# A change to a kernel

A Trainium2 kernel in Tile. Each change is traced through the code before it is run; then its result is given, and at the end why.

## The inputs

From the reference program:

~~~python
D_MODEL = 1024
BATCH = 1
SEQ = 128
DEPTH = 2
DEC_BATCH = 1
DEC_SEQ = 256
PAST_LEN = 128
GRID_W = 64
CHUNK = 128
N_GROUPS_A = 4
D_A = D_MODEL
N_HEADS = 8
HEAD_DIM = D_MODEL // (2 * N_HEADS)
V_DIM = 2 * HEAD_DIM
ATTN_W = N_HEADS * V_DIM
D_FF = ((8 * D_MODEL // 3 + 127) // 128) * 128
IN_W = 2 * D_A + 3 * ATTN_W + 2 * D_MODEL
N_MOD = 9
ROPE_THETA = 10000.0
Q_BLOCK = 128
EPS = 1e-6
kernel_name = 'hybrid_dit_gmlp_diffattn_step'
_first_inputs = setup_inputs
_narrow_inputs = setup_inputs
~~~

The reference program's inputs, by name, type and shape:

~~~text
x_prompt: float32 [1, 128, 1024]
x_sample: float32 [1, 256, 1024]
cache_k: float32 [1, 2, 128, 8, 128]
cache_v: float32 [1, 2, 128, 8, 128]
c: float32 [1, 1024]
c_ctx: float32 [1024]
w_mod: float32 [2, 1024, 9216]
b_mod: float32 [2, 9216]
g_norm: float32 [2, 3, 1024]
ffn1_w13: float32 [2, 1024, 5632]
ffn1_w2: float32 [2, 2816, 1024]
w_in: float32 [2, 1024, 7168]
sgu_gain: float32 [2, 1024]
w_spatial: float32 [2, 4, 128, 128]
b_spatial: float32 [2, 4, 128]
lam: float32 [2, 4, 64]
subln_gain: float32 [2, 128]
w_branch_a: float32 [2, 1024, 1024]
w_branch_b: float32 [2, 1024, 1024]
w_out: float32 [2, 1024, 1024]
ffn2_w13: float32 [2, 1024, 5632]
ffn2_w2: float32 [2, 2816, 1024]
g_final: float32 [1024]
~~~

## The kernel

This version passes the check below. Parts that the changes do not touch are left out, as marked.

~~~python
import math
from contextlib import ExitStack
import concourse.bass as bass
import concourse.tile as tile
from concourse import mybir
from concourse.masks import make_identity
from concourse._compat import with_exitstack
F32 = mybir.dt.float32
F32R = mybir.dt.float32r
AF = mybir.ActivationFunctionType
ALU = mybir.AluOpType
AX = mybir.AxisListType
P = 128
# ... lines 14 to 20 stand in the diff
GRID_W = 64
# ... lines 22 to 30 stand in the diff
    tc: tile.TileContext,
    a: dict,
):
    nc = tc.nc
    T, V, S, G = nc.tensor, nc.vector, nc.scalar, nc.gpsimd
    cp = ctx.enter_context(tc.tile_pool(name="cp", bufs=1))
    sp = ctx.enter_context(tc.tile_pool(name="sp", bufs=1))
    pp = ctx.enter_context(tc.tile_pool(name="pp", bufs=1, space=bass.MemoryType.PSUM))
    def ps_mm():
        return pp.tile([P, 512], F32, tag="mm", name="mm", bufs=4)
    def tmp(w=NT):
        return sp.tile([P, w], F32, tag="t", name="t", bufs=4)
    def tiny(w, tag="y"):
        return sp.tile([P, w], F32, tag=tag, name=tag, bufs=6)
    ident = cp.tile([P, P], F32, name="ident")
    ones = cp.tile([P, P], F32, name="ones")
    epst = cp.tile([P, 1], F32, name="epst")
    nhalf = cp.tile([P, 4], F32, name="nhalf")
    cos_t = cp.tile([P, 256], F32, name="cos_t")
    sin_t = cp.tile([P, 256], F32, name="sin_t")
    cond = cp.tile([P, KD, 2], F32, name="cond")
    scond = cp.tile([P, KD, 32], F32, name="scond")
    bmod = cp.tile([P, DEPTH, 9, KD], F32, name="bmod")
    gnorm = cp.tile([P, DEPTH, 3, KD], F32, name="gnorm")
    sgain = cp.tile([P, DEPTH, KD], F32, name="sgain")
    sublng = cp.tile([P, DEPTH], F32, name="sublng")
    gfin = cp.tile([P, KD], F32, name="gfin")
    neglam = cp.tile([P, DEPTH], F32, name="neglam")
    modT = cp.tile([P, DEPTH, 9, KD, 2], F32, name="modT")
    amod = cp.tile([P, 3, KD, 2], F32, name="amod")
    x = cp.tile([P, KD, NT], F32, name="x")
    h_hi = cp.tile([P, KD, NT], F32R, name="h_hi")
    h_lo = cp.tile([P, KD, NT], F32R, name="h_lo")
    def slot(i, shape, dt=F32):
        return sp.tile(shape, dt, tag=f"S{i}", name=f"S{i}")
# ... lines 66 to 68 left out
    class Job:
        def __init__(self, keys, gen, mods=(), pre=None):
            self.first = len(chunks)
            chunks.extend(keys)
            self.n = len(keys)
            self.gen = gen
            self.mods = mods
            jobs.append(self)
    raw_of = {}
# ... lines 78 to 83 stand in the diff
        def see(key):
            if key not in seen:
                seen.add(key)
                order.append(key)
        for j in jobs:
            for m in j.mods:
                see(m)
            if j.n:
                lim = min(len(chunks), j.first + max(j.n, 1) + W_BUFS - 1)
                if j.n > W_BUFS:
                    lim = min(len(chunks), j.first + W_BUFS)
                while upto < lim:
                    see(chunks[upto][:-1])
                    upto += 1
                while upto < min(len(chunks), j.first + j.n + W_BUFS - 1):
                    see(chunks[upto][:-1])
                    upto += 1
    def dram_of(key):
        ap = a[key[0]]
        for i in key[1:]:
            ap = ap[i]
        return ap
    def load_next():
        while st["loaded"] < len(order) and st["loaded"] < st["done"] + RAW_BUFS:
            key = order[st["loaded"]]
            t = sp.tile([P, 2048], F32, tag="raw", name="raw", bufs=RAW_BUFS)
            nc.sync.dma_start(out=t, in_=dram_of(key))
            raw_of[key] = t
# ... lines 112 to 118 stand in the diff
        while st["split"] <= c:
            i = st["split"]
            key = chunks[i]
            half = key[-1]
            raw = raw_of[key[:-1]][:, half * 1024:(half + 1) * 1024]
            hi = sp.tile([P, 1024], F32R, tag="whi", name="whi", bufs=W_BUFS)
            lo = sp.tile([P, 1024], F32R, tag="wlo", name="wlo", bufs=W_BUFS)
            S.activation(out=hi, in_=raw, func=AF.Copy)
            V.tensor_tensor(out=lo, in0=raw, in1=hi.bitcast(F32), op=ALU.subtract)
            split_of[i] = (hi, lo)
            st["split"] += 1
            if half == 1:
                pair_done(key[:-1])
    def w_get(c):
        split_upto(c + W_BUFS - 1)
        return split_of.pop(c)
    bg = []
    def run_bg(n=1):
        for _ in range(n):
            if bg:
                bg.pop(0)()
    def step():
        while True:
# ... lines 142 to 154 left out
    def fill(n):
        for _ in range(n):
            if not step():
                return
    def run_until(job_index):
        while st["job"] < job_index or (st["job"] == job_index and st["cur"] is not None):
            if not step():
                return
    def mm3(ps, w_hi, w_lo, r_hi, r_lo, first, last):
        T.matmul(ps, lhsT=w_hi, rhs=r_hi, start=first, stop=False)
        T.matmul(ps, lhsT=w_lo, rhs=r_hi, start=False, stop=False)
        T.matmul(ps, lhsT=w_hi, rhs=r_lo, start=False, stop=last)
    def col_job(key, rhs, evac):
        def gen(c):
            hi, lo = w_get(c)
            ps = ps_mm()
            r_hi, r_lo = rhs()
            for kt in range(KD):
                sl = slice(kt * P, (kt + 1) * P)
                mm3(ps[:, :NT], hi[:, sl], lo[:, sl], r_hi[:, kt, :], r_lo[:, kt, :], kt == 0, kt == KD - 1)
                yield
            evac(ps[:, :NT])
        Job([key], gen)
    def group_job(keys, rhs, evacs, make):
        def gen(c):
# ... lines 180 to 184 left out
            for kt in range(KD):
# ... lines 186 to 189 left out
                sl = slice(kt * P, (kt + 1) * P)
# ... lines 191 to 196 left out
    def tokmajor_job(keys, lhs, evac, mods=None):
        state = {}
        def mk(i):
            def gen(c):
# ... lines 201 to 204 left out
                for k2 in range(2):
                    kt = 2 * i + k2
                    sl = slice(k2 * 512, (k2 + 1) * 512)
                    for j in range(3):
                        ts_ = slice(j * P, (j + 1) * P)
                        ps = state["ps"][j]
                        first, last = kt == 0, kt == KD - 1
                        T.matmul(ps, lhsT=l_hi[:, kt, ts_], rhs=hi[:, sl], start=first, stop=False)
                        T.matmul(ps, lhsT=l_hi[:, kt, ts_], rhs=lo[:, sl], start=False, stop=False)
                        T.matmul(ps, lhsT=l_lo[:, kt, ts_], rhs=hi[:, sl], start=False, stop=last)
                        if j == 0:
                            yield
                        elif j == 1:
                            yield
                        else:
                            yield
                            yield
# ... lines 222 to 224 left out
            return gen
        for i in range(4):
            Job([keys[i]], mk(i))
            if mods:
                mods.put()
    def split_act(dst_hi, dst_lo, src):
        S.activation(out=dst_hi, in_=src, func=AF.Copy)
# ... lines 232 to 238 stand in the diff
            key = ("w_mod", l, pc, j)
            raw = raw_of[key]
            for k2 in range(2):
                kt = 2 * j + k2
                for c in range(4):
                    T.matmul(
                        ps[32 * c:32 * c + 32, :],
                        lhsT=scond[:, kt, :],
                        rhs=raw[:, k2 * 1024 + c * 256:k2 * 1024 + (c + 1) * 256],
                        start=kt == 0, stop=kt == KD - 1,
                        tile_position=(0, 32 * c),
                    )
            pair_done(key)
            yield
        m = tmp(256)
        S.activation(out=m, in_=ps, func=AF.Copy)
        yield
        tp = big[:, 1, :256].rearrange("p (f c n) -> p f c n", f=2, c=4)
        for f in range(2):
            T.transpose(out=big[:, 1, f * P:(f + 1) * P], in_=m[:, f * P:(f + 1) * P], identity=ident)
        dst = modT[:, l, pc].rearrange("p (c f) n -> p c f n", f=2)
        b = bmod[:, l, pc].rearrange("p (c f) -> p c f", f=2)
        for f in range(2):
# ... lines 262 to 288 stand in the diff
            for _ in range(n):
                if not self.todo:
                    return
                go, ks = self.take()
                def gen(c, go=go):
                    go()
                    return iter(())
                Job([], gen, mods=ks)
        def rest(self):
            self.put(len(self.todo))
# ... lines 299 to 305 stand in the diff
        S.activation(out=sq, in_=x[:, dt, :], func=AF.Square)
        if dt < KD - 1:
            V.tensor_tensor(out=nst["acc"], in0=nst["acc"], in1=sq, op=ALU.add)
        else:
            nst["last"] = sq
    def rsqrt(v, w, E):
        r = tiny(w, "yr")
        e = tiny(w, "ye")
        G.tensor_tensor(out=r, in0=v, in1=nhalf[:, 0:w], op=ALU.pow)
        E.tensor_tensor(out=e, in0=v, in1=r, op=ALU.mult)
        if E is G:
            G.tensor_tensor(out=e, in0=e, in1=r, op=ALU.mult)
            G.tensor_scalar(out=e, in0=e, scalar1=-0.5, scalar2=1.5, op0=ALU.mult, op1=ALU.add)
            G.tensor_tensor(out=r, in0=e, in1=r, op=ALU.mult)
        else:
            E.scalar_tensor_tensor(out=e, in0=e, scalar=-0.5, in1=r, op0=ALU.mult, op1=ALU.mult)
            E.scalar_tensor_tensor(out=r, in0=e, scalar=1.5, in1=r, op0=ALU.add, op1=ALU.mult)
        return r
    def norm_stats0():
        nst["st"] = pp.tile([P, 2, 3, 2], F32, tag="ms", name="ms")
        for j in range(3):
            sl = slice(j * P, (j + 1) * P)
# ... lines 328 to 331 left out
    def norm_stats():
        stt = nst["st"]
        for j in range(3):
            sl = slice(j * P, (j + 1) * P)
# ... lines 336 to 340 left out
    def norm_bcast():
        r = nst["r"]
        rb = pp.tile([P, NT], F32, tag="ms", name="ms")
        dg = tmp()
        for j in range(3):
            sl = slice(j * P, (j + 1) * P)
# ... lines 347 to 395 left out
        Job([], gen, mods=[k for _, ks in steps for k in ks])
# ... lines 397 to 402 left out
    def ffn(l, i, w13, w2, mods, first=3):
        g_hi, g_lo = {}, {}
        pc_sh, pc_gt = 3 * i, 3 * i + 2
        def g_tile(f):
            b = f // 8
            if b not in g_hi:
                g_hi[b] = slot(2 * b, [P, 8, NT], F32R)
                g_lo[b] = slot(2 * b + 1, [P, 8, NT], F32R)
            return g_hi[b][:, f % 8, :], g_lo[b][:, f % 8, :]
        s_of = {}
        def gate_evac(f):
            def e(ps):
                s = tmp()
                S.activation(out=s, in_=ps, func=AF.Silu)
                s_of[f] = s
            return e
        def up_evac(f):
            def e(ps):
                s = s_of.pop(f)
                hi, lo = g_tile(f)
                V.tensor_tensor(out=s, in0=s, in1=ps, op=ALU.mult)
                split_act(hi, lo, s)
            return e
        keys, evs = [], []
        for f in range(NFF):
            keys += [(w13, l, f, 0), (w13, l, f, 1)]
            evs += [gate_evac(f), up_evac(f)]
# ... lines 430 to 438 stand in the diff
                hi, lo = w_get(c)
                for t in range(8):
                    dt, kt = divmod(ci * 8 + t, NFF)
                    if kt == 0:
                        pst["ps"] = ps_mm()
                    ps = pst["ps"]
                    sl = slice(t * P, (t + 1) * P)
                    a_hi, a_lo = g_tile(kt)
                    mm3(ps[:, :NT], hi[:, sl], lo[:, sl], a_hi, a_lo, kt == 0, kt == NFF - 1)
                    yield
                    if kt == NFF - 1:
                        update_x(l, pc_gt, dt, ps[:, :NT])
# ... lines 451 to 456 stand in the diff
        def u_evac(f):
            def e(ps):
                if "u" not in m:
                    m["u"] = slot(0, [P, KD, NT])
                S.activation(out=m["u"][:, f, :], in_=ps, func=AF.Gelu_apprx_tanh)
            return e
        def zv_evac(hf):
            def e(j, ps):
                if "zv" not in m:
                    m["zv"] = slot(1, [P, 3, D])
                    m["ssq"] = tiny(6, "ys")
                z = m["zv"][:, j, hf * 512:(hf + 1) * 512]
                S.activation(out=z, in_=ps, func=AF.Gelu_apprx_tanh)
                S.activation(out=ps, in_=z, func=AF.Square, accum_out=m["ssq"][:, 2 * j + hf:2 * j + hf + 1])
            return e
        def sgu_prep():
            m["ws"] = sp.tile([P, 4, P], F32, tag="e", name="ws", bufs=2)
# ... lines 474 to 486 stand in the diff
            V.tensor_tensor(out=v, in0=q[:, :, 0], in1=q[:, :, 1], op=ALU.add)
            V.tensor_scalar(out=v, in0=v, scalar1=1.0 / D, scalar2=EPS, op0=ALU.mult, op1=ALU.add)
            m["r"] = rsqrt(v, 3, G)
        def sgu_scale(j):
            V.tensor_scalar(
                out=m["zv"][:, j, :], in0=m["zv"][:, j, :], scalar1=m["r"][:, j:j + 1],
                scalar2=None, op0=ALU.mult)
        def sgu_block(cb):
            def f():
                if "a" not in m:
                    m["a"] = (slot(2, [P, KD, NT], F32R), slot(3, [P, KD, NT], F32R))
                ps = pp.tile([P, 3, P], F32, tag="tp", name="tp")
                g = cb // 2
                for j in range(3):
                    T.matmul(
                        ps[:, j, :], lhsT=m["zv"][:, j, cb * P:(cb + 1) * P], rhs=m["ws"][:, g, :],
                        start=True, stop=True)
                t = tmp()
                V.scalar_tensor_tensor(
                    out=t.rearrange("p (j q) -> p j q", j=3), in0=ps, scalar=sgain[:, l, cb:cb + 1],
                    in1=m["bb"][:, g:g + 1, :].to_broadcast([P, 3, P]), op0=ALU.mult, op1=ALU.add)
                V.tensor_tensor(out=t, in0=t, in1=m["u"][:, cb, :], op=ALU.mult)
                split_act(m["a"][0][:, cb, :], m["a"][1][:, cb, :], t)
            return f
# ... lines 511 to 531 stand in the diff
                    m["v"] = slot(1, [P, 3, D])
                sl = slice(hf * 512, (hf + 1) * 512)
                if j == 1:
# ... lines 535 to 565 stand in the diff
            return e
        def wk(pair, half):
            return ("w_in", l, pair, half)
        prep = lambda: sgu_prep()
        Job([], lambda c: iter_once(prep))
        group_job([wk(0, 0), wk(0, 1), wk(1, 0)], rhs_h, [u_evac(f) for f in range(3)], make_h(l, 1, SH2))
        def push_sgu():
            bg.append(sgu_norm)
            bg.append(lambda: (sgu_scale(0), sgu_scale(1)))
            bg.append(lambda: (sgu_scale(2), sgu_block(0)()))
            for cb in range(1, KD):
                bg.append(sgu_block(cb))
        col_job(wk(1, 1), rhs_h, u_evac(3))
        tokmajor_job([wk(4, 0), wk(4, 1), wk(5, 0), wk(5, 1)], rhs_h, zv_evac(0), mods)
        tokmajor_job([wk(6, 0), wk(6, 1), wk(7, 0), wk(7, 1)], rhs_h, zv_evac(1), mods)
        Job([], lambda c: iter_once(push_sgu))
# ... lines 582 to 590 stand in the diff
        mods.rest()
# ... lines 592 to 616 stand in the diff
        def rhs_m():
            return m["mg"]
        for f in range(0, KD, 2):
            for d in range(2):
                col_job(wk(24 + f // 2, d), rhs_h, gate_evac(1, f + d))
            for d in range(2):
                col_job(("w_branch_b", l, f // 2, d), rhs_b, b_evac(f + d))
        for f in range(KD):
            col_job(("w_out", l, f // 2, f % 2), rhs_m, lambda ps, f=f: update_x(l, GT2, f, ps))
        units = [(h, j) for h in range(NH) for j in range(3)]
# ... lines 627 to 643 stand in the diff
            e = sp.tile([P, 2, NT], F32, tag="e", name="e", bufs=2)
            z = tiny(2, "yz")
            for i in range(2):
                S.activation(
                    out=e[:, i, 0:nk], in_=sc[:, i, 0:nk], func=AF.Exp, scale=0.125,
                    bias=mx[:, i:i + 1], accum_out=z[:, i:i + 1])
            us[n] = dict(e=e, z=z, nk=nk)
        def phase_c(n):
            u = us[n]
            e, z, nk = u["e"], u["z"], u["nk"]
            c = tiny(1, "yc")
            V.reciprocal(out=c, in_=z[:, 1:2])
            V.scalar_tensor_tensor(
                out=c, in0=z[:, 0:1], scalar=neglam[:, l:l + 1], in1=c, op0=ALU.mult, op1=ALU.mult)
            V.scalar_tensor_tensor(
                out=e[:, 0, 0:nk], in0=e[:, 1, 0:nk], scalar=c, in1=e[:, 0, 0:nk], op0=ALU.mult, op1=ALU.add)
        def phase_t(n):
            u = us[n]
            nk = u["nk"]
            tp = pp.tile([P, NT], F32, tag="tp", name="tp")
            for b in range(nk // P):
                sl = slice(b * P, (b + 1) * P)
                T.transpose(out=tp[:, sl], in_=u["e"][:, 0, sl], identity=ident)
            at = sp.tile([P, NT], F32, tag="at", name="at", bufs=1)
            S.activation(out=at[:, 0:nk], in_=tp[:, 0:nk], func=AF.Copy)
            u["at"] = at
        def phase_p(n):
            h, j = units[n]
# ... lines 672 to 681 stand in the diff
            junk = tmp(P)
            ms = tiny(1, "yo")
            S.activation(out=junk, in_=o, func=AF.Square, scale=1.0 / math.sqrt(P), accum_out=ms)
            z2 = tiny(1, "y2")
            G.tensor_tensor(out=z2, in0=u["z"][:, 0:1], in1=u["z"][:, 0:1], op=ALU.mult)
            G.tensor_scalar(out=z2, in0=z2, scalar1=EPS, scalar2=None, op0=ALU.mult)
            G.tensor_tensor(out=z2, in0=z2, in1=ms, op=ALU.add)
            u["r"] = rsqrt(z2, 1, G)
            u["o"] = o
        def phase_o(n):
            u = us[n]
            ob = tmp(P)
            S.activation(out=ob, in_=u["o"], func=AF.Copy, scale=u["r"])
            u["ob"] = ob
        def phase_x(n):
            h, j = units[n]
            u = us.pop(n)
            if "b" not in m:
                m["b"] = (slot(4, [P, KD, NT], F32R), slot(5, [P, KD, NT], F32R))
            tp = pp.tile([P, P], F32, tag="ms", name="ms")
            T.transpose(out=tp, in_=u["ob"], identity=ident)
            js = slice(j * P, (j + 1) * P)
            hi, lo = m["b"][0][:, h, js], m["b"][1][:, h, js]
            S.activation(out=hi, in_=tp, func=AF.Copy, scale=sublng[:, l:l + 1])
            V.scalar_tensor_tensor(
                out=lo, in0=tp, scalar=sublng[:, l:l + 1], in1=hi.bitcast(F32), op0=ALU.mult, op1=ALU.subtract)
        def attention():
# ... lines 709 to 726 stand in the diff
                if n >= 2:
                    phase_x(n - 2)
                if 1 <= n <= nu:
                    phase_p(n - 1)
                fill(2)
            run_until(att_end)
        return att_start, attention
# ... lines 734 to 748 stand in the diff
            make_h(0, 0, SH1)(0)
            yield
# ... lines 751 to 767 stand in the diff
    norm_job(make_h(1, 2, SH3), mods)
    ffn(1, 2, "ffn2_w13", "ffn2_w2", mods)
    plan_order()
    order.insert(7, order.pop(8))
    with tc.manual_schedule():
        make_identity(nc, ident)
        V.memset(ones, 1.0)
        V.memset(nhalf, -0.5)
        V.memset(scond, 0.0)
        nc.scalar.dma_start(out=cond, in_=a["cond"])
        load_next()
# ... lines 779 to 803 stand in the diff
        while step():
            pass
        norm_stats0()
        norm_stats()
        norm_bcast()
        y = slot(0, [P, KD, NT])
        for dt in range(KD):
            V.scalar_tensor_tensor(
                out=y[:, dt, :], in0=x[:, dt, :], scalar=gfin[:, dt:dt + 1], in1=nst["rb"],
                op0=ALU.mult, op1=ALU.mult)
            nc.sync.dma_start(out=a["y"][:, dt, :], in_=y[:, dt, :])
def _cols(w, n0, n):
    L = w.shape[0]
    t = w[:, :, n0:n0 + n].reshape(L, 8, 128, n // 256, 2, 128)
    return t.transpose(0, 3, 2, 4, 1, 5).reshape(L, n // 256, 128, 2048)
def _rows(w, n0):
    L = w.shape[0]
    t = w[:, :, n0:n0 + 1024].reshape(L, 2, 4, 128, 2, 512)
    return t.transpose(0, 4, 1, 3, 2, 5).reshape(L, 4, 128, 2048)
def kernel(**inputs):
    import numpy as np
    import concourse.bacc as _bacc
    import concourse.tile as _tile
    from concourse import mybir as _mybir
    from concourse.bass_utils import run_bass_kernel_spmd as _run
    i = {k: np.asarray(v) for k, v in inputs.items()}
# ... lines 830 to 836 stand in the diff
    arr["b_mod"] = i["b_mod"].reshape(L, 9, 8, 128).transpose(3, 0, 1, 2)
    arr["g_norm"] = i["g_norm"].reshape(L, 3, 8, 128).transpose(3, 0, 1, 2)
    for n in ("ffn1", "ffn2"):
        w = i[n + "_w13"].reshape(L, 8, 128, 2, 22, 128)
        arr[n + "_w13"] = w.transpose(0, 4, 2, 3, 1, 5).reshape(L, 22, 128, 2048)
        w = i[n + "_w2"].reshape(L, 22, 128, 8, 128).transpose(0, 3, 1, 2, 4).reshape(L, 11, 16, 128, 128)
        arr[n + "_w2"] = w.transpose(0, 1, 3, 2, 4).reshape(L, 11, 128, 2048)
    w = i["w_in"]
    qk = w[:, :, 2048:4096].reshape(L, 8, 128, 2, 8, 128).transpose(0, 4, 2, 3, 1, 5).reshape(L, 8, 128, 2048)
    arr["w_in"] = np.concatenate(
        [_cols(w, 0, 1024), _rows(w, 1024), qk, _rows(w, 4096), _cols(w, 5120, 1024), _cols(w, 6144, 1024)], axis=1)
    for n in ("w_branch_a", "w_branch_b", "w_out"):
        arr[n] = _cols(i[n], 0, 1024)
    arr["sgu_gain"] = i["sgu_gain"].reshape(L, 8, 128).transpose(2, 0, 1)
    arr["w_spatial"] = i["w_spatial"].transpose(0, 3, 1, 2)
    arr["b_spatial"] = i["b_spatial"].reshape(L, 4, 128)
    arr["lam"] = i["lam"].reshape(L * 4 * 64)
    arr["subln_gain"] = i["subln_gain"].T
    arr["g_final"] = i["g_final"].reshape(8, 128).T
    arr["cache_k"] = i["cache_k"][0].transpose(0, 2, 3, 1)
    arr["cache_v"] = i["cache_v"][0].transpose(0, 2, 1, 3)
    n = np.arange(256)
    row, col = (n // GRID_W).astype(np.float32), (n % GRID_W).astype(np.float32)
    fr = np.float32(10000.0) ** (-np.arange(0, 32, 2, dtype=np.float32) / np.float32(32))
    p = np.arange(128)
    ang = np.where(((p % 64) < 32)[:, None], row[None, :], col[None, :]) * fr[p % 16][:, None]
    arr["cos"] = np.cos(ang).astype(np.float32)
    arr["sin"] = (np.where((p % 32) < 16, -1.0, 1.0)[:, None] * np.sin(ang)).astype(np.float32)
    outs = {"y": (128, 8, 384), "new_k": (L, 8, 128, 128), "new_v": (L, 128, 1024)}
    nc = _bacc.Bacc("TRN2", target_bir_lowering=False, num_devices=1)
    arrays, aps = {}, {}
    for k, v in arr.items():
        arrays[f"in_{k}"] = c(v)
        aps[k] = nc.dram_tensor(f"in_{k}", v.shape, _mybir.dt.float32, kind="ExternalInput").ap()
    for k, s in outs.items():
        aps[k] = nc.dram_tensor(f"out_{k}", s, _mybir.dt.float32, kind="ExternalOutput").ap()
    with _tile.TileContext(nc) as tc:
        hybrid_step(tc, aps)
    r = _run(nc, [arrays], core_ids=[0])
    o = {k: r.results[0][f"out_{k}"] for k in outs}
# ... lines 877 to 880 stand in the diff
~~~

## The check

Each version is built for the chip and then run in the instruction-level simulator with its race detector on. The run must end, and the outputs must be finite and agree with the reference within bounds. A version can fail by a data race, a semaphore race, a deadlock, NaN or inf, wrong values, a read of memory that it has not written, or a refusal by the build. The simulator fills memory that was never written with NaN and refuses most reads of bytes that still belong to an earlier tile. Tile gives a tile its slot at its first write; tiles of one tag take their slots in the order in which the code first writes them, while other ready work may be reordered; a deadlock over slots is found when the kernel is built. The race detector takes semaphore waits and drains, with what follows from them, as order. Queue order serves between TensorE's matmuls and transposes, except in the row-tile case below; on another engine it does not order a compute instruction's write after an earlier compute instruction's read, whatever the distance. It also counts as data races, when nothing orders them, two engines on one PSUM bank and 32-partition quadrant, reads included; two matmuls from different row tiles of one tiling mode into one bank and quadrant; and two Pool instructions in which different Q7 cores both read or both write the same 16 partitions, the cores being counted from each operand's start partition. A wait on an engine's compute instruction covers its earlier compute instructions. Most reads of SBUF or PSUM bytes last written under another tensor's name are refused, padding included.

## Change 1, to the kernel above

~~~diff
--- before.py
+++ after.py
@@ -14,7 +14,6 @@
 D = 1024
 KD = 8
 NT = 384
-NCTX = 128
 DEPTH = 2
 NFF = 22
 NH = 8
@@ -22,9 +21,12 @@
 EPS = 1e-6
 SWAP16 = [(i + 16) % 32 for i in range(32)]
 RAW_BUFS = 4
+PER_HEAD = 27
 W_BUFS = 4
 SH1, SC1, GT1, SH2, SC2, GT2, SH3, SC3, GT3 = range(9)
-TOK = ((0, 0, 128), (1, 128, 384))
+TOK = ((1, 0, 256), (0, 256, 384))
+CTXS = slice(256, 384)
+LATS = slice(0, 256)
 @with_exitstack
 def hybrid_step(
     ctx: ExitStack,
@@ -78,6 +80,7 @@
     split_of = {}
     st = {"loaded": 0, "done": 0, "split": 0, "job": 0, "cur": None}
     order = []
+    gone = set()
     def plan_order():
         seen = set()
         upto = 0
@@ -112,7 +115,9 @@
             st["loaded"] += 1
     def pair_done(key):
         del raw_of[key]
-        st["done"] += 1
+        gone.add(key)
+        while st["done"] < st["loaded"] and order[st["done"]] in gone:
+            st["done"] += 1
         load_next()
     def split_upto(c):
         c = min(c, len(chunks) - 1)
@@ -232,7 +237,15 @@
         V.tensor_tensor(out=dst_lo, in0=src, in1=dst_hi.bitcast(F32), op=ALU.subtract)
     def mod_keys(l, pc):
         return [("w_mod", l, pc, j) for j in range(4)]
-    def mod_piece(l, pc, wide=False):
+    def mod_finish(l, pc):
+        if pc in (SC1, SC2, SC3):
+            i = pc // 3
+            V.scalar_tensor_tensor(
+                out=amod[:, i], in0=modT[:, l, pc], scalar=1.0,
+                in1=gnorm[:, l, i, :].unsqueeze(2).to_broadcast([P, KD, 2]), op0=ALU.add, op1=ALU.mult)
+        elif pc in (GT1, GT2, GT3):
+            V.tensor_scalar(out=modT[:, l, pc], in0=modT[:, l, pc], scalar1=0.5, scalar2=None, op0=ALU.mult)
+    def mod_piece(l, pc):
         big = pp.tile([P, 2, 512], F32, tag="sc", name="sc")
         ps = big[:, 0, :256]
         for j in range(4):
@@ -262,27 +275,66 @@
             V.tensor_tensor(
                 out=dst[:, :, f, :], in0=tp[:, f, :, 0:2],
                 in1=b[:, :, f:f + 1].to_broadcast([P, 4, 2]), op=ALU.add)
-        if pc in (SC1, SC2, SC3):
-            i = pc // 3
-            V.scalar_tensor_tensor(
-                out=amod[:, i], in0=modT[:, l, pc], scalar=1.0,
-                in1=gnorm[:, l, i, :].unsqueeze(2).to_broadcast([P, KD, 2]), op0=ALU.add, op1=ALU.mult)
-        elif pc in (GT1, GT2, GT3):
-            V.tensor_scalar(out=modT[:, l, pc], in0=modT[:, l, pc], scalar1=0.5, scalar2=None, op0=ALU.mult)
+        mod_finish(l, pc)
+        yield
+    def mod_piece_v(l, pc):
+        acc0 = sp.tile([P, 1024], F32, tag="KA", name="acc0")
+        acc1 = [sp.tile([P, 512], F32, tag=t, name="acc1") for t in ("KL", "kf")]
+        parts = [(0, slice(0, 1024), acc0), (1, slice(0, 512), acc1[0]), (1, slice(512, 1024), acc1[1])]
+        for j in range(4):
+            key = ("w_mod", l, pc, j)
+            raw = raw_of[key]
+            for k2 in range(2):
+                kt = 2 * j + k2
+                for n, cols, acc in parts:
+                    src = raw[:, k2 * 1024 + cols.start:k2 * 1024 + cols.stop]
+                    s = scond[:, kt, n:n + 1]
+                    if kt == 0:
+                        V.tensor_scalar(out=acc, in0=src, scalar1=s, scalar2=None, op0=ALU.mult)
+                    else:
+                        V.scalar_tensor_tensor(
+                            out=acc, in0=src, scalar=s, in1=acc, op0=ALU.mult, op1=ALU.add)
+                if k2 == 1:
+                    pair_done(key)
+                yield
+        big = pp.tile([P, 2, 512], F32, tag="sc", name="sc")
+        srcs = [acc0[:, 0:512], acc0[:, 512:1024], acc1[0], acc1[1]]
+        for g in range(4):
+            T.matmul(
+                big[32 * g:32 * g + 32, 0, :], lhsT=ones[:, 0:32], rhs=srcs[g], start=True, stop=True,
+                tile_position=(0, 32 * g))
+        ms = [tmp(256), tmp(256)]
+        for f in range(2):
+            S.activation(out=ms[f], in_=big[:, 0, f * 256:(f + 1) * 256], func=AF.Copy)
+        yield
+        for b in range(4):
+            T.transpose(
+                out=big[:, 1, b * P:(b + 1) * P], in_=ms[b // 2][:, (b % 2) * P:(b % 2 + 1) * P], identity=ident)
+        tp = big[:, 1, :].rearrange("p (b n f x) -> p n f b x", b=4, n=2, f=2)
+        dst = modT[:, l, pc].rearrange("p (f b) n -> p f b n", f=2)
+        bm = bmod[:, l, pc].rearrange("p (f b) -> p f b", f=2)
+        for n in range(2):
+            V.tensor_tensor(out=dst[:, :, :, n], in0=tp[:, n, :, :, 0], in1=bm, op=ALU.add)
+        mod_finish(l, pc)
         yield
     class Mods:
-        def __init__(self, pieces):
+        def __init__(self, pieces=(), pieces_v=()):
             self.todo = []
             for l, pc in pieces:
-                it = [None]
+                it = [None, mod_piece]
                 ks = mod_keys(l, pc)
                 for n in range(6):
                     self.todo.append((it, l, pc, ks[n:n + 1]))
+            for l, pc in pieces_v:
+                it = [None, mod_piece_v]
+                ks = mod_keys(l, pc)
+                for n in range(10):
+                    self.todo.append((it, l, pc, ks[n // 2:n // 2 + 1] if n % 2 == 0 else []))
         def take(self):
             it, l, pc, ks = self.todo.pop(0)
             def go():
                 if it[0] is None:
-                    it[0] = mod_piece(l, pc)
+                    it[0] = it[1](l, pc)
                 next(it[0])
             return go, ks
         def put(self, n=1):
@@ -299,7 +351,7 @@
     nst = {}
     def norm_sq(dt):
         if dt == 0:
-            nst["acc"] = sp.tile([P, NT], F32, tag="acc", name="acc")
+            nst["acc"] = sp.tile([P, NT], F32, tag="at", name="acc")
             S.activation(out=nst["acc"], in_=x[:, dt, :], func=AF.Square)
             return
         sq = tmp()
@@ -430,9 +482,10 @@
         group_job(keys[:first], rhs_h, evs[:first], make_h(l, i, pc_sh))
         for c in range(first, 2 * NFF):
             col_job(keys[c], rhs_h, evs[c])
+            if c == first and l == 0 and i == 0:
+                Job([], lambda c: iter_once(small_loads))
             if c % 2 == 0:
                 mods.put()
-        mods.rest()
         pst = {}
         def mk(ci):
             def gen(c):
@@ -451,6 +504,8 @@
             return gen
         for ci in range(NFF):
             Job([(w2, l, ci // 2, ci % 2)], mk(ci))
+            mods.put()
+        assert not mods.todo
     def mixer(l, mods):
         lam_init = 0.8 - 0.6 * math.exp(-0.3 * l)
         m = {}
@@ -474,13 +529,6 @@
             nc.sync.dma_start(out=m["ws"], in_=a["w_spatial"][l])
             m["bb"] = sp.tile([P, 4, P], F32, tag="e", name="bb", bufs=2)
             nc.sync.dma_start(out=m["bb"], in_=a["b_spatial"][l].partition_broadcast(P))
-            load_cache(0)
-        kc, vc = {}, {}
-        def load_cache(h):
-            kc[h] = sp.tile([P, P], F32, tag="kc", name="kc", bufs=2)
-            nc.sync.dma_start(out=kc[h], in_=a["cache_k"][l, h])
-            vc[h] = sp.tile([P, P], F32, tag="vc", name="vc", bufs=2)
-            nc.sync.dma_start(out=vc[h], in_=a["cache_v"][l, h])
         def sgu_norm():
             q = m["ssq"].rearrange("p (j f) -> p j f", f=2)
             v = tiny(3, "yv")
@@ -511,21 +559,46 @@
         def flush_bg():
             while bg:
                 run_bg(1)
-        qk = {}
-        def qk_evac(h, which):
+        qf, kf, qa, ka, kl, vc = {}, {}, {}, {}, {}, {}
+        def rope(lat):
+            sw = tmp(256)
+            V.stream_shuffle(out=sw, in_=lat, mask=SWAP16)
+            V.tensor_tensor(out=sw, in0=sw, in1=sin_t, op=ALU.mult)
+            V.tensor_tensor(out=lat, in0=lat, in1=cos_t, op=ALU.mult)
+            V.tensor_tensor(out=lat, in0=lat, in1=sw, op=ALU.add)
+        def q_evac(h):
             def e(ps):
-                t = sp.tile([P, NT], F32, tag="qk"[which], name="qk"[which], bufs=2)
-                S.activation(out=t, in_=ps, func=AF.Copy)
-                if which:
-                    nc.sync.dma_start(out=a["new_k"][l, h], in_=t[:, 0:NCTX])
-                lat = t[:, NCTX:NT]
-                sw = tmp(256)
-                V.stream_shuffle(out=sw, in_=lat, mask=SWAP16)
-                V.tensor_tensor(out=sw, in0=sw, in1=sin_t, op=ALU.mult)
-                V.tensor_tensor(out=lat, in0=lat, in1=cos_t, op=ALU.mult)
-                V.tensor_tensor(out=lat, in0=lat, in1=sw, op=ALU.add)
-                qk[h, which] = t
+                qf[h] = sp.tile([P, NT], F32, tag="qf", name="qf")
+                S.activation(out=qf[h], in_=ps, func=AF.Copy)
+                rope(qf[h][:, LATS])
             return e
+        def k_evac(h):
+            def e(ps):
+                t = sp.tile([P, 512], F32, tag="kf", name="kf")
+                nc.sync.dma_start(out=t[:, 0:P], in_=a["cache_k"][l, h])
+                S.activation(out=t[:, P:512], in_=ps, func=AF.Copy)
+                nc.sync.dma_start(out=a["new_k"][l, h], in_=t[:, 384:512])
+                rope(t[:, P:384])
+                kf[h] = t
+                if h == 0:
+                    build(0)
+            return e
+        def build(h):
+            q, k = qf.pop(h), kf.pop(h)
+            qa[h] = sp.tile([P, 2, NT], F32R, tag="QA", name="QA")
+            ka[h] = sp.tile([P, 2, 512], F32R, tag="KA", name="KA")
+            kl[h] = sp.tile([P, 512], F32R, tag="KL", name="KL")
+            lower, upper = slice(0, 64), slice(64, 128)
+            for i, own, oth in ((0, lower, upper), (1, upper, lower)):
+                S.activation(out=qa[h][own, i, :], in_=q[own, :], func=AF.Copy)
+                V.tensor_copy(out=ka[h][own, i, :], in_=k[own, :])
+                S.activation(out=ka[h][oth, i, :], in_=k[own, :], func=AF.Copy)
+                V.tensor_tensor(
+                    out=qa[h][oth, i, :], in0=q[own, :], in1=qa[h][own, i, :].bitcast(F32), op=ALU.subtract)
+                V.tensor_tensor(
+                    out=kl[h][own, :], in0=k[own, :], in1=ka[h][own, i, :].bitcast(F32), op=ALU.subtract)
+            vc[h] = sp.tile([P, P], F32, tag="vc", name="vc", bufs=2)
+            nc.sync.dma_start(out=vc[h], in_=a["cache_v"][l, h])
         def v_evac(hf):
             def e(j, ps):
                 if "v" not in m:
@@ -535,31 +608,35 @@
                     V.tensor_copy(out=m["v"][:, j, sl], in_=ps)
                 else:
                     S.activation(out=m["v"][:, j, sl], in_=ps, func=AF.Copy)
-                if j == 0:
-                    nc.sync.dma_start(out=a["new_v"][l][:, sl], in_=m["v"][:, 0, sl])
+                if j == 2:
+                    nc.sync.dma_start(out=a["new_v"][l][:, sl], in_=m["v"][:, 2, sl])
             return e
         tg = {}
         def gate_evac(which, f):
             def e(ps):
-                t = sp.tile([P, NT], F32, tag="tg", name="tg", bufs=2)
+                if which == 0:
+                    if "ma" not in m:
+                        m["ma"] = slot(0, [P, KD, NT])
+                    t = m["ma"][:, f, :]
+                else:
+                    if f % 2 == 0:
+                        tg["t"] = sp.tile([P, 2, NT], F32, tag="QA", name="tg")
+                    t = tg["t"][:, f % 2, :]
                 S.activation(out=t, in_=ps, func=AF.Tanh, scale=0.5)
-                tg[which, f] = t
             return e
         def a_rhs():
             flush_bg()
             return m["a"]
         def a_evac(f):
             def e(ps):
-                if "ma" not in m:
-                    m["ma"] = slot(0, [P, KD, NT])
                 V.scalar_tensor_tensor(
-                    out=m["ma"][:, f, :], in0=tg.pop((0, f)), scalar=1.0, in1=ps, op0=ALU.add, op1=ALU.mult)
+                    out=m["ma"][:, f, :], in0=m["ma"][:, f, :], scalar=1.0, in1=ps, op0=ALU.add, op1=ALU.mult)
             return e
         def b_evac(f):
             def e(ps):
                 if "mg" not in m:
                     m["mg"] = (slot(2, [P, KD, NT], F32R), slot(3, [P, KD, NT], F32R))
-                t = tg.pop((1, f))
+                t = tg["t"][:, f % 2, :]
                 V.scalar_tensor_tensor(out=t, in0=t, scalar=1.0, in1=ps, op0=ALU.add, op1=ALU.mult)
                 V.tensor_tensor(out=t, in0=t, in1=m["ma"][:, f, :], op=ALU.add)
                 split_act(m["mg"][0][:, f, :], m["mg"][1][:, f, :], t)
@@ -582,9 +659,9 @@
         for f in range(4, 8):
             col_job(wk(f // 2, f % 2), rhs_h, u_evac(f))
             mods.put()
-        col_job(wk(8, 0), rhs_h, qk_evac(0, 0))
+        col_job(wk(8, 0), rhs_h, q_evac(0))
         mods.put()
-        col_job(wk(8, 1), rhs_h, qk_evac(0, 1))
+        col_job(wk(8, 1), rhs_h, k_evac(0))
         vk = [wk(16 + i // 2, i % 2) for i in range(8)]
         tokmajor_job(vk[:4], rhs_h, lambda j, ps: (flush_bg() if j == 0 else None, v_evac(0)(j, ps)))
         tokmajor_job(vk[4:], rhs_h, v_evac(1))
@@ -592,25 +669,23 @@
         att_start = len(jobs)
         side = []
         for f in range(0, KD, 2):
-            side.append(("ga", f))
-            side.append(("ba", f))
-        PER = 27
+            side += [("ga", f), ("ga", f + 1), ("ba", f), ("ba", f + 1)]
         pos, hq = 0, 1
         qk_job = {}
         while side or hq < NH:
-            if hq < NH and (not side or pos + 32 > PER * hq - 10):
-                col_job(wk(8 + hq, 0), rhs_h, qk_evac(hq, 0))
-                col_job(wk(8 + hq, 1), rhs_h, qk_evac(hq, 1))
+            if hq < NH and (not side or pos + 8 > PER_HEAD * hq - 31):
+                col_job(wk(8 + hq, 0), rhs_h, q_evac(hq))
+                col_job(wk(8 + hq, 1), rhs_h, k_evac(hq))
                 qk_job[hq] = len(jobs)
                 hq += 1
+                pos += 16
             else:
                 kind, f = side.pop(0)
-                for d in range(2):
-                    if kind == "ga":
-                        col_job(wk(20 + f // 2, d), rhs_h, gate_evac(0, f + d))
-                    else:
-                        col_job(("w_branch_a", l, f // 2, d), a_rhs, a_evac(f + d))
-            pos += 16
+                if kind == "ga":
+                    col_job(wk(20 + f // 2, f % 2), rhs_h, gate_evac(0, f))
+                else:
+                    col_job(("w_branch_a", l, f // 2, f % 2), a_rhs, a_evac(f))
+                pos += 8
         att_end = len(jobs)
         def rhs_b():
             return m["b"]
@@ -627,17 +702,14 @@
         us = {}
         def phase_s(n):
             h, j = units[n]
-            q, k = qk[h, 0], qk[h, 1]
-            nk = P if j == 0 else NT
+            keys = slice(0, 384) if j < 2 else slice(384, 512)
+            nk = keys.stop - keys.start
             sc = pp.tile([P, 2, 512], F32, tag="sc", name="sc")
+            js = slice(j * P, (j + 1) * P)
             for i in range(2):
                 rows = slice(i * 64, (i + 1) * 64)
-                lq = q[rows, j * P:(j + 1) * P]
-                if j == 0:
-                    T.matmul(sc[:, i, 0:P], lhsT=lq, rhs=k[rows, 0:P], start=True, stop=True)
-                else:
-                    T.matmul(sc[:, i, 0:P], lhsT=lq, rhs=kc[h][rows, :], start=True, stop=True)
-                    T.matmul(sc[:, i, P:NT], lhsT=lq, rhs=k[rows, P:NT], start=True, stop=True)
+                T.matmul(sc[:, i, 0:nk], lhsT=qa[h][:, i, js], rhs=ka[h][:, i, keys], start=True, stop=False)
+                T.matmul(sc[:, i, 0:nk], lhsT=qa[h][rows, i, js], rhs=kl[h][rows, keys], start=False, stop=True)
             mx = tiny(2, "ym")
             V.tensor_reduce(out=mx, in_=sc[:, :, 0:nk], op=ALU.max, axis=AX.X)
             V.tensor_scalar(out=mx, in0=mx, scalar1=-0.125, scalar2=None, op0=ALU.mult)
@@ -672,10 +744,10 @@
             u = us[n]
             at = u["at"]
             hs = slice(h * P, (h + 1) * P)
-            if j == 0:
-                vs = [m["v"][:, 0, hs]]
+            if j == 2:
+                vs = [m["v"][:, 2, hs]]
             else:
-                vs = [vc[h], m["v"][:, 1, hs], m["v"][:, 2, hs]]
+                vs = [vc[h], m["v"][:, 0, hs], m["v"][:, 1, hs]]
             o = ps_mm()[:, 0:P]
             for b, vv in enumerate(vs):
                 T.matmul(o, lhsT=at[:, b * P:(b + 1) * P], rhs=vv, start=b == 0, stop=b == len(vs) - 1)
@@ -709,18 +781,16 @@
             nu = len(units)
             for n in range(nu + 2):
                 if n < nu:
-                    h, j = units[n]
-                    if j == 0 and h in qk_job:
-                        run_until(qk_job[h])
-                    if j == 2 and h + 1 < NH:
-                        load_cache(h + 1)
                     phase_s(n)
+                if 1 <= n <= nu:
+                    phase_t(n - 1)
                 if n >= 2:
                     phase_o(n - 2)
-                fill(2)
-                if 1 <= n <= nu:
-                    phase_t(n - 1)
-                fill(2)
+                if n < nu and units[n][1] == 2 and units[n][0] + 1 < NH:
+                    h = units[n][0] + 1
+                    run_until(qk_job[h])
+                    build(h)
+                fill(4)
                 if n < nu:
                     phase_c(n)
                 fill(3)
@@ -734,15 +804,33 @@
     def iter_once(f):
         f()
         return iter(())
+    def small_loads():
+        for t, n in ((sgain, "sgu_gain"), (sublng, "subln_gain"), (gfin, "g_final"), (cos_t, "cos"), (sin_t, "sin")):
+            nc.sync.dma_start(out=t, in_=a[n])
+        lamb = sp.tile([P, DEPTH, 4, 64], F32, tag="e", name="lamb", bufs=2)
+        nc.sync.dma_start(out=lamb.rearrange("p l r d -> p (l r d)"), in_=a["lam"].partition_broadcast(P))
+        lp = tmp(256).rearrange("p (l r d) -> p l r d", l=2, r=2)
+        lv = lamb.rearrange("p l (r two) d -> p l r two d", two=2)
+        V.tensor_tensor(out=lp, in0=lv[:, :, :, 0, :], in1=lv[:, :, :, 1, :], op=ALU.mult)
+        le = tiny(4, "yl")
+        le3 = le.rearrange("p (l r) -> p l r", l=2)
+        V.tensor_reduce(out=le3, in_=lp, op=ALU.add, axis=AX.X)
+        S.activation(out=le, in_=le, func=AF.Exp)
+        V.tensor_tensor(out=neglam, in0=le3[:, :, 1], in1=le3[:, :, 0], op=ALU.subtract)
+        for l in range(DEPTH):
+            lam_init = 0.8 - 0.6 * math.exp(-0.3 * l)
+            V.tensor_scalar(out=neglam[:, l:l + 1], in0=neglam[:, l:l + 1], scalar1=-lam_init, scalar2=None, op0=ALU.add)
+            V.tensor_scalar(out=sublng[:, l:l + 1], in0=sublng[:, l:l + 1], scalar1=1.0 - lam_init, scalar2=None, op0=ALU.mult)
     def start_job():
         def gen(c):
             n = 0
             for pc in (SC1, SH1):
                 for _ in mod_piece(0, pc):
                     n += 1
-                    if n == 8:
+                    if n == 6:
                         norm_stats0()
                         norm_stats()
+                    if n == 8:
                         norm_bcast()
                     if n == 9:
                         split_upto(1)
@@ -751,17 +839,17 @@
         Job([], gen, mods=mod_keys(0, SC1) + mod_keys(0, SH1))
     start_job()
     marks = []
-    ffn(0, 0, "ffn1_w13", "ffn1_w2", Mods([(0, GT1), (0, SC2), (0, SH2)]), first=2)
-    mods = Mods([(0, GT2), (0, SC3), (0, SH3)])
+    ffn(0, 0, "ffn1_w13", "ffn1_w2", Mods((), [(0, p) for p in (GT1, SC2, SH2, SC3)]), first=2)
+    mods = Mods([(0, GT2), (0, SH3)])
     norm_job(make_h(0, 1, SH2), mods)
     marks.append(mixer(0, mods))
-    mods = Mods([(0, GT3), (1, SC1), (1, SH1)])
+    mods = Mods([(0, GT3)], [(1, SC1), (1, SH1)])
     norm_job(make_h(0, 2, SH3), mods)
     ffn(0, 2, "ffn2_w13", "ffn2_w2", mods)
-    mods = Mods([(1, GT1), (1, SC2), (1, SH2)])
+    mods = Mods([(1, GT1)], [(1, p) for p in (SC2, SH2, SC3)])
     norm_job(make_h(1, 0, SH1), mods)
     ffn(1, 0, "ffn1_w13", "ffn1_w2", mods)
-    mods = Mods([(1, GT2), (1, SC3), (1, SH3)])
+    mods = Mods([(1, GT2), (1, SH3)])
     norm_job(make_h(1, 1, SH2), mods)
     marks.append(mixer(1, mods))
     mods = Mods([(1, GT3)])
@@ -779,25 +867,10 @@
         for kt in range(0, KD, 4):
             nc.sync.dma_start(out=x[:, kt:kt + 4, :], in_=a["x"][:, kt:kt + 4, :])
         S.activation(out=scond[:, :, 0:2], in_=cond, func=AF.Silu)
-        for t, n in ((bmod, "b_mod"), (gnorm, "g_norm"), (sgain, "sgu_gain"), (sublng, "subln_gain"),
-                     (gfin, "g_final"), (cos_t, "cos"), (sin_t, "sin")):
+        for t, n in ((bmod, "b_mod"), (gnorm, "g_norm")):
             nc.scalar.dma_start(out=t, in_=a[n])
-        lamb = sp.tile([P, DEPTH, 4, 64], F32, tag="e", name="lamb", bufs=2)
-        nc.scalar.dma_start(out=lamb.rearrange("p l r d -> p (l r d)"), in_=a["lam"].partition_broadcast(P))
         for dt in range(KD):
             norm_sq(dt)
-        lp = tmp(256).rearrange("p (l r d) -> p l r d", l=2, r=2)
-        lv = lamb.rearrange("p l (r two) d -> p l r two d", two=2)
-        V.tensor_tensor(out=lp, in0=lv[:, :, :, 0, :], in1=lv[:, :, :, 1, :], op=ALU.mult)
-        le = tiny(4, "yl")
-        le3 = le.rearrange("p (l r) -> p l r", l=2)
-        V.tensor_reduce(out=le3, in_=lp, op=ALU.add, axis=AX.X)
-        S.activation(out=le, in_=le, func=AF.Exp)
-        V.tensor_tensor(out=neglam, in0=le3[:, :, 1], in1=le3[:, :, 0], op=ALU.subtract)
-        for l in range(DEPTH):
-            lam_init = 0.8 - 0.6 * math.exp(-0.3 * l)
-            V.tensor_scalar(out=neglam[:, l:l + 1], in0=neglam[:, l:l + 1], scalar1=-lam_init, scalar2=None, op0=ALU.add)
-            V.tensor_scalar(out=sublng[:, l:l + 1], in0=sublng[:, l:l + 1], scalar1=1.0 - lam_init, scalar2=None, op0=ALU.mult)
         for start, att in marks:
             run_until(start)
             att()
@@ -830,7 +903,7 @@
     c = np.ascontiguousarray
     L = DEPTH
     arr = {}
-    xa = np.concatenate([i["x_prompt"][0], i["x_sample"][0]], axis=0)
+    xa = np.concatenate([i["x_sample"][0], i["x_prompt"][0]], axis=0)
     arr["x"] = xa.T.reshape(8, 128, 384).transpose(1, 0, 2)
     arr["cond"] = np.stack([i["c_ctx"], i["c"][0]], axis=1).reshape(8, 128, 2).transpose(1, 0, 2)
     arr["w_mod"] = i["w_mod"].reshape(L, 4, 2, 128, 9, 1024).transpose(0, 4, 1, 3, 2, 5).reshape(L, 9, 4, 128, 2048)
@@ -877,4 +950,4 @@
     y = o["y"].transpose(2, 1, 0).reshape(384, 1024)
     new_k = o["new_k"].transpose(0, 3, 1, 2)[None]
     new_v = o["new_v"].reshape(1, L, 128, 8, 128)
-    return c(y[:128])[None], c(y[128:])[None], c(new_k), c(new_v)
+    return c(y[256:])[None], c(y[:256])[None], c(new_k), c(new_v)
~~~

### Trace

1. Diff in order.
- Constants: `NCTX` goes, `PER_HEAD`, `CTXS`, `LATS` come, `TOK` puts the 256 latent tokens first.
- `gone` and `pair_done`: raw slots are counted as done in order only.
- `mod_finish`, `mod_piece_v`, `Mods`: vector modulation on tags KA, KL, kf, sc, t.
- `norm_sq`: `acc` moves to tag "at".
- `ffn`: `small_loads` job, puts in the w2 phase, an assert.
- mixer: tags q, k, kc, tg give way to qf, kf, QA, KA, KL; gates go into slot 0 or QA; job list and attention order change.
- `small_loads`, `start_job`, Mods lists, host order.

2. Put counts. `ffn(0,0)`: four pieces of 10 entries make 40. Puts are c = 2, 4, ..., 42 (21) plus 22 in w2, so 43. `ffn(0,2)`: 6+20 = 26 against at least 42. `ffn(1,0)`: 6+30 = 36. The assert holds. `mod_piece_v` yields 8+1+1 = 10 times, matching `range(10)`; at n = 8, `ks[4:5]` is empty. GT1 finishes at the tenth put, before the w2 phase reads it.

3. Can a mod key held across two puts starve the raw loads? In the w13 phase, job c (even) has split chunks through c+3 before its put, so key m stands at `order[st["done"]]`. Before its second half runs, jobs c+1 and c+2 need only pair (c+4, c+5), index m+1. `load_next` reaches m+3. In w2 half a pair lies between puts, so even less is needed. After a norm job, two pairs of the next ffn are already ahead of m in the order, so group and first column job need at most about m+3. In `start_job`, n == 9 follows SH1's third key; order position 7 is the first weight pair, and `done` is 7 with 11 loaded. `split_upto(1)` finds its raw.

4. `mod_piece_v` arithmetic. `acc0` holds n=0, 1024 columns; `acc1` holds n=1 in halves. Row group g = 2n+f of bank 0 receives column sums. The four matmuls are column tiles of one 128-row tile, on disjoint quadrants. Transposing column block b yields position b*128 + 32*(2n+f) + x, which is `"(b n f x)"`; column f*512 + b*128 + p is kd = 4f+b, as `dst` has it. Each add has one PSUM input. ACT reads bank 0 while transposes write bank 1, and they wait for `ms` anyhow.

5. Tag t while `ms` spans a yield: two `ms` tiles, the pending gate tile and, after it, the next gate tile make four successive allocations, with at most three live. The tag has 4 slots. `update_x` is left out and is not guessed at.

6. amod is shared by both layers. (0,SC3) is written in `ffn(0,0)`; layer 0's third norm reads it before (1,SC3) is written in `ffn(1,0)`. (1,SC1) comes after layer 0's first use. No overwrite precedes its reader.

7. Space. cp: x, h_hi, h_lo 36864 plus constants 6496 (each padded to 32) = 43360. sp: slots 73728, raw 32768, whi and wlo 32768, t 6144, e 6144, at 1536, vc 1024, and QA 3072 + KA 4096 + KL 2048 + kf 2048 + qf 1536 = 12800; sum 166912. Ten printed tiny tags at 192 give 1920. The total is 212192; the Trainium skill's SBUF page gives about 208 KiB usable. The roughly 600 left hold three more tiny tags; `norm_stats` has five unseen lines, so this is narrow. The change itself adds 12800 - 11776 = 1024. PSUM: mm 4, sc 2, ms 1, tp 1 is unchanged.

8. Single-buffered qf and kf: must `build(h)` precede `q_evac(h+1)`? Each column job takes 8 steps, each unit 4+3+2 = 9. `build(h)` sits after 27h-9 steps. Running the list: q jobs begin at pos 0, 16, 48, 72, 104, 128, 152. q_evac for hq = 2, 3, 4, 7 falls near 24, 56, 80, 160; the builds before it at 18, 45, 72, 153. The order holds. Ends at 16, 32, 64, 88, 120, 144, 168 precede builds at 18, 45, 72, 99, 126, 153, 180, so `run_until` forces nothing. Total 240 steps against 26*9 = 234 fills: the second gates, which take tag QA, are not reached while qa lives.

9. QA, KA, KL have one slot. `build(h)` runs after `phase_s` of the j == 2 unit of head h-1, the last reader of qa, ka, kl. vc has two slots, and the j == 2 product does not read vc. `at` is written by `phase_t(n-1)` and read by `phase_p(n-1)` in the same iteration. `e` of unit n-2 is finished before unit n takes its slot.

10. Bytes of `kf`: the DMA fills 0:128, ACT 128:512, both before `build`. Latents 128:384 get rope; new_k reads 384:512, which rope does not write. Score keys 0:384 for j < 2 and 384:512 for j = 2 agree with `vs`.

11. Score product: for i = 0, ka's lower and upper rows both hold rounded k; qa lower holds rounded q, upper the residue. Full K=128 gives hi*hi + lo*hi; the K=64 matmul adds qhi*klo. The remaining question is the row tiles: `kl[h][rows, keys]` uses row tile 0 in bank 0 and row tile 64 in bank 1. Two different row tiles of the 64-row mode never share a bank; the full-array matmul is of another mode. `start=True` on the full matmul clears the bank's `has_written` bits, not its data, and the second accumulates.

12. `build` operands: 64 partitions starting at 0 or 64; each two-input V instruction reads both inputs at one quadrant, as the Trainium skill's VectorE page asks; only the output lies elsewhere. Rounding of ka is done by V on own rows and ACT on the others. If they differed by a rounding, the own-row residue would still follow V's value, with a small error from qlo.

13. Slot 0: `gate_evac(0, f)` now writes "ma" over u. The last reader, `sgu_block`, is flushed by `flush_bg() if j == 0` in the first v job, before att_start. The QA gate tile is fully written per half before `b_evac` reads it.

14. `small_loads` runs in the first ffn, before any mixer reads sgain, cos_t, neglam. `ws` and `bb` take "e" long after `lamb`. Host order: x, y, new_v (j == 2) and TOK agree.

15. No fault was followed to failure. Riskiest are the space margin of step 7 and the one-slot kf and QA; kf is closed by `pos + 8 > PER_HEAD * hq - 31`. The forecast is a pass.

Verdict before the run: it passes the check (chance of passing: 80 in 100).

### Result

The version passed the check.

## Why change 1 passed

A near version deadlocked:

~~~text
DeadlockException: Deadlock detected!
Tile qf_4344 (needed by I-4345, InstActivation from kernel.py::571) is waiting for a slot of tag 'qf' (without tag= or offset=, a tile's tag is its name) of pool 'sp' (bufs=1); all of that tag's slots are held by qf_4198.
Tile kf_4441 (needed by I-4442, InstDMACopy from kernel.py::577) is waiting for a slot of tag 'kf' (without tag= or offset=, a tile's tag is its name) of pool 'sp' (bufs=1); all of that tag's slots are held by kf_4278.
If the tiles on a line above must be live at the same time, raise bufs= for their tag or give some of them another tag.
  line 947, in kernel: with _tile.TileContext(nc) as tc:
~~~

From that version to this one:

~~~diff
--- before.py
+++ after.py
@@ -22,4 +22,5 @@
 SWAP16 = [(i + 16) % 32 for i in range(32)]
 RAW_BUFS = 4
+PER_HEAD = 27
 W_BUFS = 4
 SH1, SC1, GT1, SH2, SC2, GT2, SH3, SC3, GT3 = range(9)
@@ -669,23 +670,21 @@
         side = []
         for f in range(0, KD, 2):
-            side.append(("ga", f))
-            side.append(("ba", f))
-        PER = 27
+            side += [("ga", f), ("ga", f + 1), ("ba", f), ("ba", f + 1)]
         pos, hq = 0, 1
         qk_job = {}
         while side or hq < NH:
-            if hq < NH and (not side or pos + 32 > PER * hq - 14):
+            if hq < NH and (not side or pos + 8 > PER_HEAD * hq - 31):
                 col_job(wk(8 + hq, 0), rhs_h, q_evac(hq))
                 col_job(wk(8 + hq, 1), rhs_h, k_evac(hq))
                 qk_job[hq] = len(jobs)
                 hq += 1
+                pos += 16
             else:
                 kind, f = side.pop(0)
-                for d in range(2):
-                    if kind == "ga":
-                        col_job(wk(20 + f // 2, d), rhs_h, gate_evac(0, f + d))
-                    else:
-                        col_job(("w_branch_a", l, f // 2, d), a_rhs, a_evac(f + d))
-            pos += 16
+                if kind == "ga":
+                    col_job(wk(20 + f // 2, f % 2), rhs_h, gate_evac(0, f))
+                else:
+                    col_job(("w_branch_a", l, f // 2, f % 2), a_rhs, a_evac(f))
+                pos += 8
         att_end = len(jobs)
         def rhs_b():
~~~

The likeliest break was the one-slot tags `qf` and `kf`. On the ACT queue, `q_evac(h)` must stand after `build(h-1)`, which reads the old `qf`. The rule, from the message and the printed code: a tile waits for its tag's slot, and with `bufs=1` under `tc.manual_schedule()` the old tile's readers must not come later on the waiting queue.

One attention iteration fills 4+3+2 = 9 steps, so `build(h)` stands after 9(3h-1) = 27h-9. Taking one step per yield (`step` is not printed), `q_evac(hq)` falls at `pos` + 8 and must exceed 27hq-36. `pos + 8 > PER_HEAD * hq - 31` demands that with 5 to spare. Evacuations for heads 2 to 7 come at 24, 56, 80, 112, 136, 160; builds of heads 1 to 6 at 18, 45, 72, 99, 126, 153.

The near version tested `pos + 32 > PER * hq - 14`, which guarantees only `pos` + 8 > 27hq-38, and placed jobs in pairs of 16 steps. Its q jobs start at 0, 16, 48, 64, 96, 128, 144. Head 7 evacuates at about 152, before `build(6)` at 153; head 4 ties at 72. The message shows `qf_4344` waiting on `qf_4198`, and `kf_4441` on `kf_4278`. It names no head; 4 is likely: its tie at 72 does not exceed, and it comes before head 7.

The trace in hindsight. Step 8 decided it: it put the new evacuations against the earlier builds, and its printed starts, ends and builds recount correctly. The total of 240 against 234 fills also holds.



Step 8 rests on the left-out body of `step` for 8 steps per column job. Step 7 rests on left-out tiny tags; its 212192 bytes recount, and the pass settles that the kernel fits in this build. Step 5 left `update_x` open, and the pass shows no slot cycle there. The pass settles nothing about the chip.

To carry over. When a double-buffered tile becomes single-buffered and its producer is interleaved by a step count, compute for every trip the step of the new write and of the last read of the old tile, and check that the placement condition implies that order.
